# A change to a kernel

A Trainium2 kernel in Tile. Each change is traced through the code before it is run; then its result is given, and at the end why.

## The inputs

From the reference program:

~~~python
D_MODEL = 2048
BATCH = 1
SEQ = 256
DEPTH = 1
A_HEAD_DIM = 128
A_WIDTH = D_MODEL // 2
A_HEADS = A_WIDTH // A_HEAD_DIM
A_CHUNK = 64
B_HEAD_DIM = 128
B_WIDTH = D_MODEL // 2
B_HEADS = B_WIDTH // B_HEAD_DIM
Q_BLOCK = 128
D_FF = -(-(8 * D_MODEL) // (3 * 256)) * 256
N_IN = 4 * A_WIDTH + 3 * B_WIDTH + B_HEADS + 2 * D_MODEL
RMS_EPS = 1e-6
CHUNK = 64
N_META = 16
D_RWKV = 1024
RWKV_HEAD = 64
N_RWKV_HEADS = D_RWKV // RWKV_HEAD
D_DECAY_LORA = 64
D_AAA_LORA = 64
D_CONV = 1024
CONV_GROUP = 64
CONV_WIDTH = 3
LNX_EPS = 64e-5
RW_COLS = 4 * D_RWKV + D_DECAY_LORA + D_AAA_LORA
CV_COLS = 4 * D_CONV
IN_COLS = RW_COLS + CV_COLS
D_MIX = D_RWKV + D_CONV
_drawn_inputs = setup_inputs
def setup_inputs(seed=0):
    out = dict(first_inputs(seed))
    for name, value in second_inputs(seed + 1).items():
        if name != "x":
            out[name + "_2"] = value
    return out
def setup_inputs(seed=0):
    import zlib
    import numpy as np
    out = dict(_drawn_inputs(seed))
    spreads = {}
    factors = {'hgrn_norm_w': 4.455,
     'norm_mix_post': 2.983,
     'norm_ffn_pre': 3.057,
     'norm_ffn_post': 13.102,
     'w_lora_up_2': 5.448,
     'a0_2': 7.629,
     'k_k_2': 200.0,
     'k_a_2': 5.451,
     'lnx_g_2': 19.465,
     'lnx_b_2': 200.0,
     'b_fox_f': 5.033}
    for name, (base, spread) in spreads.items():
        noise = np.random.default_rng([zlib.crc32(name.encode()), seed]).standard_normal(out[name].shape)
        drawn = base * np.exp(spread * noise) if base else spread * noise
        out[name] = __import__('jax').numpy.asarray(drawn.astype(out[name].dtype))
    for name, factor in factors.items():
        out[name] = (out[name] * factor).astype(out[name].dtype)
    return out
~~~

## The kernel

This version passes the check below. Parts that the changes do not touch are left out, as marked.

~~~python
import math
from contextlib import ExitStack
import concourse.bass as bass
import concourse.tile as tile
from concourse import mybir
from concourse._compat import with_exitstack
from concourse.masks import make_identity
F32 = mybir.dt.float32
F32R = mybir.dt.float32r
U8 = mybir.dt.uint8
AF = mybir.ActivationFunctionType
ALU = mybir.AluOpType
AX = mybir.AxisListType
P = 128
D = 2048
S = 256
NM = 16
L = S + NM
KT = D // P
DFF = 5632
NH = 8
RMS_EPS = 1e-6
LNX_EPS = 64e-5
NEG = -1.0e30
WCH = 1024
# ... lines 26 to 29 left out
def bc_mid(ap, n):
    s = list(ap.shape)
    return ap.unsqueeze(1).to_broadcast([s[0], n] + s[1:])
# ... lines 33 to 41 left out
):
# ... lines 43 to 45 left out
    const = ctx.enter_context(tc.tile_pool(name="const", bufs=1))
    wpool = ctx.enter_context(tc.tile_pool(name="wpool", bufs=4))
# ... lines 48 to 50 left out
    dram = ctx.enter_context(tc.tile_pool(name="dram", bufs=1, space=bass.MemoryType.DRAM))
    def acc_bank():
        b = ps_acc.tile([P, 512], F32, name="acc")
        return b
    def mix_bank():
        b = ps_mix.tile([P, 512], F32, name="mx")
        return b
    queue = []
# ... lines 59 to 66 left out
    def pump(n):
        credit[0] = min(credit[0] + n, n)
        with ExitStack() as es:
# ... lines 70 to 72 left out
            while queue and credit[0] > 0.0:
                credit[0] -= step()
    def drain():
        while queue:
            step()
    rate = [0]
    behind = [None]
    mm_last = [None]
    def split(hi, lo, src, eng=dve):
        return (
            act.copy(hi, src),
            eng.tensor_tensor(lo, src, hi.bitcast(F32), ALU.subtract),
        )
    AHEAD = 3
    plan = []
    loaded = []
# ... lines 89 to 94 stand in the diff
            plan.append((w2, kts[k], min(ch, len(kts) - k), c0, ncol))
    def plan_cols(w2, c0, ncol, kts, width=512, ch=2):
        for c in range(c0, c0 + ncol, width):
            plan_super(w2, c, min(width, c0 + ncol - c), kts, ch)
    def load_chunk():
        w2, k0, nk, c0, ncol = plan[pos[0]]
        pos[0] += 1
        st = wpool.tile([P, WCH], F32, name="st", bufs=3)
        n = nk * ncol
        nc.sync.dma_start(
            st[:, :n].rearrange("p (k n) -> p k n", n=ncol),
            w2[k0 * P:(k0 + nk) * P, c0:c0 + ncol].rearrange("(k p) n -> p k n", p=P),
        )
        loaded.append((st[:, :n], ncol))
    def issue_chunk():
# ... lines 110 to 116 stand in the diff
            share = behind[0] is not None and queue and pos[0] % 3 == 0
            splits.append(split(wh, wl, st, pool if share else dve))
        ready.append(tuple(w.rearrange("p (k n) -> p k n", n=ncol) for w in (wh, wl)))
    def next_chunk(k0, c0, ncol):
        _, pk, nk, pc, pn = plan[pos[1]]
        assert (pk, pc, pn) == (k0, c0, ncol), (plan[pos[1]], k0, c0, ncol)
        pos[1] += 1
        while len(splits) < min(len(plan), pos[1] + AHEAD):
            issue_chunk()
        return nk, ready.pop(0)
    def feat_super(c0, ncol, nkt, hilo, n, evac):
        groups = [(m, min(P, ncol - m)) for m in range(0, ncol, P)]
        accs = [acc_bank() for _ in groups]
        k0 = 0
        while k0 < nkt:
            nk, (wh, wl) = next_chunk(k0, c0, ncol)
            ops = [hilo(k0 + k) for k in range(nk)]
            for i, ((m, mw), a) in enumerate(zip(groups, accs)):
                wide = 2 * n <= 512
                av = a[:mw, :2 * n].rearrange("p (a t) -> p a t", a=2) if wide else a[:mw, :n]
                for k in range(nk):
                    pair = ops[k]
                    first = k0 + k == 0
                    last = k0 + k == nkt - 1
                    if wide:
                        pe.matmul(av, wh[:, k, m:m + mw], pair, start=first, stop=False)
                        mm_last[0] = pe.matmul(
                            av[:, 1, :], wl[:, k, m:m + mw], pair[:, 0, :], start=False, stop=last
                        )
                    else:
                        pe.matmul(av, wh[:, k, m:m + mw], pair[:, 0, :], start=first, stop=False)
                        pe.matmul(av, wh[:, k, m:m + mw], pair[:, 1, :], start=False, stop=False)
                        mm_last[0] = pe.matmul(av, wl[:, k, m:m + mw], pair[:, 0, :], start=False, stop=last)
                if k0 + nk == nkt:
                    evac(i, av)
            k0 += nk
            pump(rate[0])
    def total(dst, ps):
        act.copy(dst, ps[:, 1, :])
        return dve.tensor_tensor(dst, ps[:, 0, :], dst, ALU.add)
# ... lines 157 to 181 stand in the diff
    ALL_KT = list(range(KT))
    plan_cols(w_in[0], 5120, 1024, ALL_KT)
    plan_cols(w_in[0], 4096, 1024, ALL_KT)
    plan_cols(w_in[0], 6144, 1032, ALL_KT, FC)
    for c in (1024, 0, 2048, 3072):
        plan_cols(w_in[0], c, 1024, ALL_KT)
    plan_cols(w_in[0], 9224, D, ALL_KT)
    plan_cols(w_in[0], 7176, D, ALL_KT)
    plan_cols(w_up_b[0], 0, D, ALL_KT[:8])
    plan_cols(w_up_a[0], 0, D, ALL_KT[:8])
    plan_cols(w_o[0], 0, D, ALL_KT)
# ... lines 193 to 199 stand in the diff
              1536, 512, 2560, 4736 + 1024, 4736 + 2048, 4736 + 3072, 4736):
        plan_super(w_in2[0], c, 512, ALL_KT)
    plan_cols(w_out[0], 0, D, OUT1_KT)
    plan_cols(w_out[0], 0, D, OUT2_KT)
    ident = const.tile([P, P], F32)
    make_identity(nc, ident)
    ones = const.tile([P, P], F32)
    dve.memset(ones, 1.0)
    eps_t = const.tile([P, 2], F32)
    dve.memset(eps_t[:, 0:1], RMS_EPS)
    dve.memset(eps_t[:, 1:2], LNX_EPS)
    eps_r = eps_t[:, 0:1]
    kpool = ctx.enter_context(tc.tile_pool(name="kpool", bufs=1, side="right"))
    mixers = ExitStack()
    cb1 = mixers.enter_context(tc.tile_pool(name="cb1", bufs=1, side="right"))
    tpool = mixers.enter_context(tc.tile_pool(name="tpool", bufs=1, side="right"))
    def T(i, dt=F32):
        t = tpool.tile([P, 2048], dt, name=f"t{i}")
        return t
    def T8(i, dt=F32):
        return T(i, dt).rearrange("p (k t) -> p k t", t=S)
# ... lines 221 to 223 left out
    scr = scr_stack.enter_context(tc.tile_pool(name="scr", bufs=2, side="right"))
    x2d = x[0]
# ... lines 226 to 228 left out
    rows = {}
# ... lines 230 to 233 left out
        rows[key] = (g, fill[g])
# ... lines 235 to 237 left out
    def pv(key, i, n=1):
        g, o = rows[key]
        return pcol[:, g, o + i:o + i + n]
# ... lines 241 to 246 left out
        for tb in range(2):
# ... lines 248 to 253 left out
    add_rows("ffn_post", r128(norm_ffn_post[0]), 0)
    add_rows("in_g", r128(norm_in_g[0]), 0)
# ... lines 256 to 259 left out
    load_x(512, 512)
    load_chunk()
    load_x(1024, 1024)
    pre_col = cb1.tile([P, 16], F32)
    b = mix_bank()
    pe.transpose(b[:, :16], pre_row, ident[:16, :16])
    hold.append(dve.tensor_copy(pre_col, b[:, :16]))
    def operand(n=S):
        t = apool.tile([P, KT, 2, n], F32R, name="opnd")
        return t
# ... lines 270 to 276 stand in the diff
            for tb in range(2):
                k = 2 * kp + j
                pe.transpose(
                    b[:, j * S + tb * P:j * S + (tb + 1) * P], xt[tb][:, k * P:(k + 1) * P], ident
                )
        bv = b.rearrange("p (k t) -> p k t", t=S)
# ... lines 283 to 289 stand in the diff
        issue_chunk()
    x_pairs = [2]
    def h_ops0(k):
        while x_pairs[0] < min(KT // 2, k // 2 + 3):
            x_pair(x_pairs[0])
            x_pairs[0] += 1
# ... lines 296 to 305 stand in the diff
        q = act.activation(dst, src, AF.Sqrt, scale=1.0 / D, bias=eps_r)
        dve.reciprocal(dst, dst)
        return q
    def spread(r2):
        dg_last[0] = dve.tensor_tensor(
            dg.rearrange("p (b t) -> p b t", t=P), bc_mid(ident, 2), bc(r2, P), ALU.mult
        )
        b = mix_bank()
        pe.matmul(b[:, :S], ones, dg, start=True, stop=True)
        return b[:, :S]
    def token_sums(b, parts):
        for tb in range(2):
            for i, t in enumerate(parts):
                pe.matmul(
                    b[:, tb:tb + 1], t[:, tb * P:(tb + 1) * P], ones[:, 0:1],
                    start=i == 0, stop=i == len(parts) - 1,
                )
    def row_scales():
        xsq = T(2)
        for tb in range(2):
            act.activation(xsq, xt[tb], AF.Square, accum_out=ssq[:, tb:tb + 1])
            yield
        inv_norm(rst, ssq)
# ... lines 329 to 339 stand in the diff
    add_rows("lb1", r128(hgrn_lb_logits[1]), 1)
    bfox = cb1.tile([P, NH], F32)
    nc.gpsimd.dma_start(bfox, b_fox_f[0].partition_broadcast(P))
    add_rows("mu", r128(mu_shift[0]), 1)
    add_rows("k_k", r128(k_k[0]), 1)
    add_rows("k_a", r128(k_a[0]), 1)
    add_rows("r_k", r_k[0].rearrange("(n a) b -> n (a b)", a=2), 1)
    add_rows("lnx_g", r128(lnx_g[0]), 1)
    add_rows("lnx_b", r128(lnx_b[0]), 1)
    for j in range(3):
        add_rows(f"conv{j}", r128(conv_w[0, j]), 1)
    cmask = cb1.tile([P, P], F32)
# ... lines 352 to 400 left out
    def params():
# ... lines 402 to 413 left out
        dve.tensor_scalar(lbt[:, 4, :], lbt[:, 3, :], -1.0, 1.0, ALU.mult, ALU.add)
        yield
    queue.append(params())
    def feat_section(c0, evac):
        for s in range(2):
            feat_super(c0 + 512 * s, 512, KT, h_ops0, S, lambda i, ps, s=s: evac(4 * s + i, ps))
    bk = T8(0)
    feat_section(5120, lambda j, ps: scaled(bk[:, j, :], ps, rr1))
    bq = T8(1)
    feat_section(4096, lambda j, ps: scaled(bq[:, j, :], ps, rr1))
    bv = T(2).rearrange("p (b n) -> p b n", n=1024)
    fz = cb1.tile([P, 5, 2, NH], F32)
    def ev_bv(s, tb, ps):
        n = min(FC, 1024 - FC * s)
        act.activation(bv[:, tb, FC * s:FC * s + n], ps[:, :n], AF.Copy, scale=rst[:, tb:tb + 1])
        if n < FC:
# ... lines 430 to 436 stand in the diff
    oa = T8(10)
    def pipeline(stages, n):
        for t in range(n + len(stages) - 1):
            for i in reversed(range(len(stages))):
                if 0 <= t - i < n:
                    stages[i](t - i)
                    yield
    exp_last = [None]
    def fox():
        dve.tensor_tensor(fz[:, 0], fz[:, 0], bc_mid(bfox, 2), ALU.add)
        act.activation(fz[:, 1], fz[:, 0], AF.Abs)
        act.activation(fz[:, 2], fz[:, 1], AF.Exp, scale=-1.0)
        act.activation(fz[:, 3], fz[:, 2], AF.Ln, bias=1.0)
        dve.tensor_scalar(fz[:, 4], fz[:, 0], 0.0, None, ALU.min)
        dve.tensor_tensor(fz[:, 4], fz[:, 4], fz[:, 3], ALU.subtract)
        yield
        b = mix_bank()
        for tb in range(2):
# ... lines 455 to 488 left out
        def turn(hd):
            lg = lgs.pop(hd)
            b = mix_bank()
            for j in range(3):
                pe.transpose(b[:, j * P:(j + 1) * P], lg[:, j * P:(j + 1) * P], ident)
            pt = pts[hd] = scr.tile([P, 3 * P], F32, name="pt", tag="pt")
            act.copy(pt, b[:, :3 * P])
# ... lines 496 to 527 left out
    hgrn_last = [None]
    def hgrn():
# ... lines 530 to 537 left out
        for g in range(2):
            hs = slice(4 * g, 4 * g + 4)
            bsc = None
            for lev in [128, 64, 32] + LEVELS:
# ... lines 542 to 549 left out
                lo = slice(0, lev)
                hi = slice(lev, 2 * lev) if lev == 128 else slice(lev - 1, 2 * lev)
# ... lines 552 to 605 left out
            for tb in range(2):
# ... lines 607 to 616 left out
                for h in range(4):
                    act.activation(on[:, h, :], b[:, h * P:(h + 1) * P], AF.Square, accum_out=st8[:, h:h + 1])
                hgrn_last[0] = act.activation(st8[:, 4:8], st8[:, 0:4], AF.Sqrt, scale=1.0 / P, bias=eps_r)
                dve.reciprocal(st8[:, 8:12], st8[:, 4:8])
                dve.tensor_tensor(on, b.rearrange("p (h n) -> p h n", n=P), bc(st8[:, 8:12], P), ALU.mult)
                yield
                b2 = mix_bank()
                for h in range(4):
                    pe.transpose(b2[:, h * P:(h + 1) * P], on[:, h, :], ident)
                ts = slice(tb * P, (tb + 1) * P)
                dve.scalar_tensor_tensor(
                    oa[:, hs, ts], b2.rearrange("p (h n) -> p h n", n=P), pv("hnw", 0),
                    ga_s[:, hs, ts], ALU.mult, ALU.mult,
                )
                yield
# ... lines 632 to 639 stand in the diff
    def ev_ag(j, ps):
        z = scr.tile([P, S], F32, name="z")
        scaled(z, ps, rr1)
# ... lines 643 to 849 stand in the diff
        b = mix_bank()
        for k in range(8):
            pe.transpose(b[:, k * NM:(k + 1) * NM], mrow[:, (8 * q + k) * P:(8 * q + k + 1) * P], ident[:NM, :NM])
        act.copy(mcol[:, 8 * q:8 * q + 8, :], b[:, :8 * NM].rearrange("p (k t) -> p k t", t=NM))
    msqt = msc[:, 1, :].rearrange("p (k t) -> p k t", t=NM)
    act.activation(msqt, mcol, AF.Square)
    mred = msc[:, 2, :NM]
    dve.tensor_reduce(mred, msqt.rearrange("p k t -> p t k"), AX.X, ALU.add)
    bm = mix_bank()
    pe.matmul(bm[:, :NM], ones, mred, start=True, stop=True)
# ... lines 860 to 869 stand in the diff
        n = L - t0
        if z is None:
            z = rw.tile([P, L], F32, name="z", bufs=2)
        dve.tensor_tensor(z[:, :n], ps, rr3[:, t0:], ALU.mult)
        om, mu = omu[:, mi:mi + 1], pv("mu", mi)
        if t0 == 0:
            act.activation(dst, z, AF.Copy, scale=om)
            dve.scalar_tensor_tensor(dst[:, 1:], z[:, :L - 1], mu, dst[:, 1:], ALU.mult, ALU.add)
        else:
            o = NM - t0
            act.activation(dst, z[:, o:n], AF.Copy, scale=om)
            dve.scalar_tensor_tensor(dst, z[:, o - 1:n - 1], mu, dst, ALU.mult, ALU.add)
    T14 = NM - 2
    def sec(c0, t0, evac):
        feat_super(c0, 512, KT, x_ops(t0), L - t0, evac)
    def k_proj(hf, ops, z):
        kT = kpool.tile([P, 4, L], F32, name="k")
        feat_super(1024 + 512 * hf, 512, KT, ops, L,
# ... lines 888 to 911 stand in the diff
    kT = k_proj(0, x_ops0, z_scr)
    drain()
    feat_super(4096, P, KT, x_ops(0), L, ev_lora)
    scr_stack.close()
    mixers.close()
    b2stack = ExitStack()
    mixpool = b2stack.enter_context(tc.tile_pool(name="mixpool", bufs=1, side="right"))
    mixt = mixpool.tile([P, KT, S], F32, name="mixt")
    rwstack = ExitStack()
    rw = rwstack.enter_context(tc.tile_pool(name="rw", bufs=1, side="right"))
    def r4(name, n=L, tag=""):
        t = rw.tile([P, 4, L], F32, name=name, tag=tag or name)
        return t[:, :, :n]
    def conv_half(hf):
# ... lines 926 to 966 left out
    def g_proj(hf):
        def ev(i, ps):
            g = rw.tile([P, S], F32, name="g", bufs=2)
            f = 4 * hf + i
            ev_shift(mixt[:, f, :], 24 + f, ps, T14)
            act.activation(g, mixt[:, f, :], AF.Sigmoid)
            pool.tensor_tensor(mixt[:, f, :], mixt[:, f, :], g, ALU.mult)
# ... lines 974 to 976 left out
    def rwkv(hf, kT, src):
# ... lines 978 to 1008 left out
        act.activation(tmp, tmp, AF.Exp, scale=-0.5)
        yield 0.6
        ein = r4("ein")
        act.activation(ein, sw, AF.Exp, scale=-EMH)
# ... lines 1013 to 1015 left out
        act.activation(sw, sw, AF.Exp, scale=EMH)
# ... lines 1017 to 1107 left out
        X = r4("X", tag="kk").rearrange("p a t -> p (a t)")[:72, :1024].rearrange("p (s t) -> p s t", t=32)
# ... lines 1109 to 1315 left out
        for _ in norm0:
# ... lines 1317 to 1352 left out
    for hf in range(2):
        if hf == 1:
            kT = k_proj(1, x_ops(0), lambda: None)
            drain()
        src = {}
# ... lines 1358 to 1368 left out
    def mix_ops(k):
        if k in (8, 9):
            ops = x0[:, k - 8]
        else:
            ops = mo[:, k]
        if k not in OUT1_KT:
            return ops
        while len(cut) < min(12, OUT1_KT.index(k) // 2 * 2 + 6):
            j = OUT1_KT[len(cut)]
            if j != 8:
                split_pair(mo[:, j:j + 2], mixt[:, j:j + 2, :])
            cut.extend((j, j + 1))
        return ops
    xt2 = [mixt[:, 8:12, :], mixt[:, 12:16, :], mixt[:, 0:4, :], rw.tile([P, 4, S], F32, name="x3", tag="u")]
    def x_cols(tb, s):
        return xt2[2 * tb + s // 2][:, 2 * (s % 2):2 * (s % 2) + 2, :].rearrange("p a t -> p (a t)")
    def ev_part(s, tb, ps):
        if s == 0 and tb == 0:
            for i in range(4):
# ... lines 1388 to 1394 stand in the diff
    nc.gpsimd.dma_start(gfr, norm_f_g.partition_broadcast(P))
    fs = rw.tile([P, 2, 8], F32, name="fs")
    def ev_out(s, tb, ps):
        xs = x_cols(tb, s)
        dve.tensor_tensor(xs, xs, ps, ALU.add)
        sqj = rw.tile([P, 512], F32, name="sqj", tag="s2", bufs=2)
        act.activation(sqj, xs, AF.Square, accum_out=fs[:, tb, s:s + 1])
        if s < 2 + tb:
            pool.tensor_tensor(xs, xs, gfr[:, 512 * s:512 * s + 512], ALU.mult)
    def finish_rows(tb):
        dve.tensor_reduce(fs[:, tb, 4:5], fs[:, tb, 0:4], AX.X, ALU.add)
        act.activation(fs[:, tb, 5:6], fs[:, tb, 4:5], AF.Sqrt, scale=1.0 / D, bias=eps_r)
        dve.reciprocal(fs[:, tb, 6:7], fs[:, tb, 5:6])
        rs = fs[:, tb, 6:7]
        for s in (0, 3, 1, 2):
            xs = x_cols(tb, s)
            if s >= 2 + tb:
                dve.scalar_tensor_tensor(xs, xs, rs, gfr[:, 512 * s:512 * s + 512], ALU.mult, ALU.mult)
            elif s == 1:
                act.activation(xs, xs, AF.Copy, scale=rs)
            else:
                dve.tensor_scalar(xs, xs, rs, None, ALU.mult)
        for hf in range(2):
            (nc.sync, nc.scalar)[hf].dma_start(
                out[0, tb * P:(tb + 1) * P, 1024 * hf:1024 * hf + 1024],
# ... lines 1420 to 1426 stand in the diff
            a = acc_bank()
            for k in OUT2_KT:
                if k % 2 == 0 and tb == 0:
                    chunks[s, k] = next_chunk(k, 512 * s, 512)[1]
                wh, wl = (w[:, k % 2, :] for w in chunks[s, k - k % 2])
                hi, lo = (mix_ops(k)[:, i, tb * P:(tb + 1) * P] for i in range(2))
                pe.matmul(a, hi, wh, start=k == OUT2_KT[0], stop=False)
                pe.matmul(a, lo, wh, start=False, stop=False)
                pe.matmul(a, hi, wl, start=False, stop=k == OUT2_KT[-1])
            ev_out(s, tb, a)
# ... lines 1437 to 1446 left out
_OUT_SHAPE = (1, S, D)
def kernel(**inputs):
# ... lines 1449 to 1453 left out
    for name in _INS:
        a = _np.ascontiguousarray(inputs[name])
        arrays[f"in_{name}_dram"] = a
        args.append(
            nc.dram_tensor(f"in_{name}_dram", a.shape, mybir.dt.from_np(a.dtype), kind="ExternalInput").ap()
        )
    args.append(nc.dram_tensor("out_0_dram", _OUT_SHAPE, F32, kind="ExternalOutput").ap())
# ... lines 1461 to 1464 left out
~~~

## The check

Each version is built for the chip and then run in the instruction-level simulator with its race detector on. The run must end, and the outputs must be finite and agree with the reference within bounds. A version can fail by a data race, a semaphore race, a deadlock, NaN or inf, wrong values, a read of memory that it has not written, or a refusal by the build. The simulator fills memory that was never written with NaN and refuses most reads of bytes that still belong to an earlier tile. Tile gives a tile its slot at its first write; tiles of one tag take their slots in the order in which the code first writes them, while other ready work may be reordered; a deadlock over slots is found when the kernel is built.

## Change 1, to the kernel above

~~~diff
--- before.py
+++ after.py
@@ -89,6 +89,7 @@
     ready = []
     splits = []
     hold = []
+    spare = []
     pos = [0, 0]
     def plan_super(w2, c0, ncol, kts, ch=2):
         for k in range(0, len(kts), ch):
@@ -110,7 +111,11 @@
         if not loaded:
             load_chunk()
         st, ncol = loaded.pop(0)
-        wh, wl = (wpool.tile([P, WCH], F32R, name=name)[:, :st.shape[1]] for name in ("wh", "wl"))
+        if spare:
+            t = T(spare.pop(0), F32R)
+            wh, wl = (t[:, i * WCH:i * WCH + st.shape[1]] for i in range(2))
+        else:
+            wh, wl = (wpool.tile([P, WCH], F32R, name=name)[:, :st.shape[1]] for name in ("wh", "wl"))
         with ExitStack() as es:
             while hold:
                 es.enter_context(tc.issue_after(hold.pop().ins))
@@ -157,25 +162,42 @@
     def scaled(dst, ps, row):
         total(dst, ps)
         dve.tensor_tensor(dst, dst, row, ALU.mult)
-    def tok_super(c0, kts, hilo, evac, ncol=512):
-        accs = [acc_bank()[:, :ncol] for _ in range(2)]
+    def tok_super(c0, kts, hilo, evac, ncol=512, head=0, tail=0, hook=None):
+        width = min(ncol, 512)
+        ch = 1024 // ncol if ncol > 512 else 2
+        keys = [(tb, h) for tb in range(2) for h in range(ncol // width)]
+        accs = {key: acc_bank()[:, :width] for key in keys}
         nkt = len(kts)
-        k0 = 0
-        while k0 < nkt:
-            nk, (wh, wl) = next_chunk(kts[k0], c0, ncol)
-            ops = [hilo(kts[k0 + k]) for k in range(nk)]
-            for tb, a in enumerate(accs):
-                for k in range(nk):
-                    hi, lo = (ops[k][:, i, tb * P:(tb + 1) * P] for i in range(2))
-                    first = k0 + k == 0
-                    last = k0 + k == nkt - 1
-                    pe.matmul(a, hi, wh[:, k, :], start=first, stop=False)
-                    pe.matmul(a, lo, wh[:, k, :], start=False, stop=False)
-                    pe.matmul(a, hi, wl[:, k, :], start=False, stop=last)
-            k0 += nk
+        n = -(-nkt // ch)
+        got = {}
+        def run(key, ci):
+            tb, h = key
+            if ci not in got:
+                got[ci] = next_chunk(kts[ci * ch], c0, ncol)
+            nk, (wh, wl) = got[ci]
+            a = accs[key]
+            for k in range(nk):
+                j = ci * ch + k
+                hi, lo = (hilo(kts[j], tb)[:, i, tb * P:(tb + 1) * P] for i in range(2))
+                wk, wm = (w[:, k, h * width:(h + 1) * width] for w in (wh, wl))
+                pe.matmul(a, hi, wk, start=j == 0, stop=False)
+                pe.matmul(a, lo, wk, start=False, stop=False)
+                mm_last[0] = pe.matmul(a, hi, wm, start=False, stop=j == nkt - 1)
+        for key in keys:
+            for ci in range(head):
+                run(key, ci)
+                if hook:
+                    hook("head", key, ci)
+        for ci in range(head, n - tail):
+            for key in keys:
+                run(key, ci)
             pump(rate[0])
-        for tb, a in enumerate(accs):
-            evac(tb, a)
+        for key in keys:
+            for ci in range(n - tail, n):
+                run(key, ci)
+                if hook:
+                    hook("tail", key, ci - n + tail)
+            evac(key[0], accs[key], key[1])
     FC = 344
     OUT1_KT = list(range(8, KT)) + list(range(4))
     OUT2_KT = list(range(4, 8))
@@ -193,7 +215,7 @@
     for c in range(0, DFF, 512):
         plan_super(w_ffn_in[0], c, 512, ALL_KT)
         plan_super(w_ffn_in[0], DFF + c, 512, ALL_KT)
-    plan_cols(w_ffn_down[0], 0, D, list(range(DFF // P)))
+    plan_cols(w_ffn_down[0], 0, D, list(range(DFF // P)), 1024, 1)
     plan_super(w_in2[0], 1024, 512, ALL_KT)
     plan_super(w_in2[0], 4096, P, ALL_KT, 8)
     for c in (0, 2048, 3072, 3584, 4224 + 1024, 4224 + 2048, 4224 + 3072, 4224,
@@ -270,7 +292,6 @@
     def split_pair(t, src):
         return split(t[:, :, 0, :], t[:, :, 1, :], src)
     ah = operand()
-    xT_sb = [T8(0), T8(1)]
     def x_pair(kp):
         b = mix_bank()
         for j in range(2):
@@ -283,7 +304,6 @@
         h = scr.tile([P, 2, S], F32, name="hq", tag="lg")
         dve.tensor_tensor(h, bv, bc(pre_col[:, 2 * kp:2 * kp + 2], S), ALU.mult)
         hold[:] = split_pair(ah[:, 2 * kp:2 * kp + 2], h)
-        act.copy(xT_sb[kp // 4][:, 2 * (kp % 4):2 * (kp % 4) + 2, :], bv)
     issue_chunk()
     for kp in range(2):
         x_pair(kp)
@@ -296,10 +316,11 @@
         return h_ops(k)
     def h_ops(k):
         return ah[:, k]
+    def h_tok(k, tb):
+        return ah[:, k]
     ssq = cb1.tile([P, 2], F32)
     rst = cb1.tile([P, 2], F32)
     rr1 = cb1.tile([P, S], F32, name="rr1")
-    xT_dram = dram.tile([2, P, 8, S], F32, name="xT_dram")
     dg = cb1.tile([P, S], F32)
     dg_last = [None]
     def inv_norm(dst, src):
@@ -329,11 +350,6 @@
         for _ in range(2):
             yield
         act.copy(rr1, spread(rst))
-        while x_pairs[0] < KT // 2:
-            yield
-        for i in range(2):
-            nc.scalar.dma_start(xT_dram[i], xT_sb[i])
-        yield
     queue.append(row_scales())
     rate[0] = 1
     add_rows("lb0", r128(hgrn_lb_logits[0]), 1)
@@ -430,7 +446,7 @@
             act.activation(fz[:, 0, tb, :], ps[:, n:], AF.Copy, scale=rst[:, tb:tb + 1])
     for s in range(3):
         tok_super(
-            6144 + FC * s, list(range(KT)), h_ops, lambda tb, ps, s=s: ev_bv(s, tb, ps), ncol=FC
+            6144 + FC * s, ALL_KT, h_tok, lambda tb, ps, h, s=s: ev_bv(s, tb, ps), ncol=FC
         )
     crep = T8(8)
     ob = T8(9)
@@ -632,8 +648,8 @@
     queue.append(hgrn())
     for s in range(2):
         tok_super(
-            2048 + 512 * s, list(range(KT)), h_ops,
-            lambda tb, ps, s=s: act.activation(
+            2048 + 512 * s, ALL_KT, h_tok,
+            lambda tb, ps, h, s=s: act.activation(
                 va[:, tb, 512 * s:512 * s + 512], ps, AF.Copy, scale=rst[:, tb:tb + 1]
             ),
         )
@@ -643,207 +659,203 @@
         act.activation(ga_s[:, j, :], z, AF.Sigmoid)
         pool.tensor_tensor(ga_s[:, j, :], ga_s[:, j, :], z, ALU.mult)
     feat_section(3072, ev_ag)
-    def gate_tiles(i0, i1, c0):
-        t = [T8(i0), T8(i1)]
-        for s in range(4):
-            feat_super(
-                c0 + 512 * s, 512, KT, h_ops, S,
-                lambda i, ps, s=s: scaled(t[s // 2][:, (4 * s + i) % 8, :], ps, rr1),
-            )
-        return t
-    gb_t = gate_tiles(0, 1, 9224)
+    def cols(s, n=512):
+        return slice(n * s, n * s + n)
+    gb_t = [T(0), T(1)]
+    for s in range(4):
+        tok_super(
+            9224 + 512 * s, ALL_KT, h_tok,
+            lambda tb, ps, h, s=s: act.activation(gb_t[tb][:, cols(s)], ps, AF.Copy, scale=rst[:, tb:tb + 1]),
+        )
     up = {}
     def pre_b():
         up["b"] = [T4(3), T4(5)]
         for q in range(4):
             ks = slice(2 * q, 2 * q + 2)
             split_pair(up["b"][q // 2][:, 2 * (q % 2):2 * (q % 2) + 2], ob[:, ks, :])
+            yield
+            g = gb_t[q // 2][:, cols(q % 2, 1024)]
             with tc.issue_after(hgrn_last[0].ins):
-                act.activation(gb_t[0][:, ks, :], gb_t[0][:, ks, :], AF.Sigmoid)
-            yield
-            with tc.issue_after(hgrn_last[0].ins):
-                act.activation(gb_t[1][:, ks, :], gb_t[1][:, ks, :], AF.Sigmoid)
+                act.activation(g, g, AF.Sigmoid)
             yield
     drain()
     queue.append(pre_b())
-    ga_t = gate_tiles(2, 8, 7176)
+    ga_t = [T(2), T(8)]
+    def ev_ga(s, tb, ps):
+        with tc.issue_after(hgrn_last[0].ins):
+            act.activation(ga_t[tb][:, cols(s)], ps, AF.Sigmoid, scale=rst[:, tb:tb + 1])
+    for s in range(4):
+        tok_super(7176 + 512 * s, ALL_KT, h_tok, lambda tb, ps, h, s=s: ev_ga(s, tb, ps))
     drain()
-    def ev_up(tiles, j, ps):
-        t = tiles[j // 8][:, j % 8, :]
-        y = scr.tile([P, S], F32, name="z")
-        total(y, ps)
-        dve.tensor_tensor(t, t, y, ALU.mult)
     def pre_a():
         for q in range(4):
             ks = slice(2 * q, 2 * q + 2)
             split_pair(up["a"][q // 2][:, 2 * (q % 2):2 * (q % 2) + 2], oa[:, ks, :])
-            act.activation(ga_t[0][:, ks, :], ga_t[0][:, ks, :], AF.Sigmoid)
             yield
-            act.activation(ga_t[1][:, ks, :], ga_t[1][:, ks, :], AF.Sigmoid)
-            yield
-    def up_section(key, evac):
-        t = up[key]
-        for s in range(4):
-            feat_super(512 * s, 512, 8, lambda k: t[k // 4][:, k % 4], S,
-                       lambda i, ps, s=s: evac(4 * s + i, ps))
+    def up_ops(key):
+        return lambda k, tb: up[key][k // 4][:, k % 4]
     up_a = operand()
     up["a"] = [up_a[:, 0:4], up_a[:, 4:8]]
     queue.append(pre_a())
-    up_section("b", lambda j, ps: ev_up(gb_t, j, ps))
+    def ev_ub(s, tb, ps):
+        g = gb_t[tb][:, cols(s)]
+        dve.tensor_tensor(g, g, ps, ALU.mult)
+    for s in range(4):
+        tok_super(512 * s, ALL_KT[:8], up_ops("b"), lambda tb, ps, h, s=s: ev_ub(s, tb, ps))
     drain()
     scr_stack.close()
     scr = scr_stack.enter_context(tc.tile_pool(name="scr2", bufs=2, side="right"))
     mg = [T4(i) for i in (3, 4, 5, 6)]
-    res = [T8(7), T8(9)]
-    for i in range(2):
-        nc.scalar.dma_start(res[i], xT_dram[i])
-    def ev_merge(j, ps):
-        t = ga_t[j // 8][:, j % 8, :]
-        y = scr.tile([P, S], F32, name="y", tag="sq", bufs=4)
-        total(y, ps)
-        dve.tensor_tensor(t, t, y, ALU.mult)
-        pool.tensor_tensor(t, t, gb_t[j // 8][:, j % 8, :], ALU.add)
-        split_pair(mg[j // 4][:, j % 4:j % 4 + 1], t.unsqueeze(1))
-    up_section("a", ev_merge)
-    def boundary(y_tiles, wkey, nkey, sxx_in, opnd, col0, rnext, sxx_out):
-        acc = scr.tile([P, S], F32, name="sacc", bufs=1)
-        last = []
-        late = []
-        def tile_of(tiles, j, n=1):
-            return tiles[j // 8][:, j % 8:j % 8 + n, :]
-        def products(j):
-            y, r = tile_of(y_tiles, j)[:, 0], tile_of(res, j)[:, 0]
-            t = acc2 if j == 0 else scr.tile([P, 2, S], F32, name="sq2", bufs=2)
-            dve.tensor_tensor(t[:, 1, :], y, r, ALU.mult)
-            act.activation(t[:, 0, :], y, AF.Square)
-            if j > 0:
-                pool.tensor_tensor(acc2, acc2, t, ALU.add)
-        def sums(t, first, final):
-            for tb in range(2):
-                pe.matmul(
-                    last[tb][:, 0:1], t[:, tb * P:(tb + 1) * P], ones[:, 0:1], start=first, stop=final
-                )
-        def ev(j, ps):
-            sq = acc if j == 0 else scr.tile([P, S], F32, name="sq", bufs=4)
-            y = tile_of(y_tiles, j)[:, 0]
-            total(y, ps)
-            q = act.activation(sq, y, AF.Square)
-            if j == 0:
+    xr = [T(7), T(9)]
+    for tb in range(2):
+        nc.scalar.dma_start(xr[tb], x2d[tb * P:(tb + 1) * P, :])
+    def row_of(vec):
+        t = T(10)
+        nc.gpsimd.dma_start(t, vec.partition_broadcast(P))
+        return t
+    wrow = row_of(norm_mix_post[0])
+    def turn4(src):
+        b = mix_bank()
+        for i in range(4):
+            pe.transpose(b[:, i * P:(i + 1) * P], src[:, i * P:(i + 1) * P], ident)
+        return b.rearrange("p (k t) -> p k t", t=P)
+    def tok(tb, c0=0):
+        return slice(c0 + tb * P, c0 + tb * P + P)
+    def ev_merge(s, tb, ps):
+        t = ga_t[tb][:, cols(s)]
+        dve.tensor_tensor(t, t, ps, ALU.mult)
+        pool.tensor_tensor(t, t, gb_t[tb][:, cols(s)], ALU.add)
+        queue.append(turn_merged(s, tb))
+    def turn_merged(s, tb):
+        b = turn4(ga_t[tb][:, cols(s)])
+        split(mg[s][:, :, 0, tok(tb)], mg[s][:, :, 1, tok(tb)], b)
+        yield
+    for s in range(4):
+        tok_super(512 * s, ALL_KT[:8], up_ops("a"), lambda tb, ps, h, s=s: ev_merge(s, tb, ps))
+    def norm_join(yw, wrow, gkey, opnd, col0, sxx_in, sxx_out):
+        sy = cb1.tile([P, 2, 6], F32, name="sy")
+        sq = cb1.tile([P, 2, 8], F32, name="sq")
+        rt = cb1.tile([P, 2], F32, name="rt")
+        def ev(tb, i, ps):
+            j = scr.tile([P, 512], F32, name="junk", bufs=2)
+            q = act.activation(j, ps, AF.Square, accum_out=sy[:, tb, i:i + 1])
+            if i == 0 and tb == 0:
                 with tc.issue_after(q.ins):
                     act.preload_act_table(AF.Sqrt)
-            if j >= KT - 4:
-                if not late:
-                    last.extend((mix_bank(), mix_bank()))
-                    sums(acc, True, False)
-                else:
-                    sums(late[-1][2], False, False)
-                late.append((j, y, sq))
-                return
-            act.activation(y, y, AF.Copy, scale=pv(wkey, j))
-            queue.append(gather(j, sq))
-        def gather(j, sq):
-            products(j)
-            if j > 0:
-                pool.tensor_tensor(acc, acc, sq, ALU.add)
-            yield
-        rows = {}
-        def finish():
-            sums(late[-1][2], False, True)
-            for tb in range(2):
-                q = act.activation(
-                    rt[:, tb:tb + 1], last[tb][:, 0:1], AF.Sqrt, scale=1.0 / D, bias=eps_r
-                )
-            dve.reciprocal(rt, rt)
-            rows["ps"] = spread(rt)
-            hold[:] = [q, dg_last[0]]
-            for j, y, _ in late:
-                dve.tensor_scalar(y, y, pv(wkey, j), None, ALU.mult)
-            rows["sb"] = scr.tile([P, S], F32, name="rr", bufs=1)
-            queue.append(next_scale())
-        def merge(k0, n, eng, row):
-            y, r = tile_of(y_tiles, k0, n), tile_of(res, k0, n)
-            dve.tensor_tensor(y, y, bc_mid(row, n), ALU.mult)
-            eng.tensor_tensor(r, r, y, ALU.add)
-            for i in range(n):
-                w = pv(nkey, k0 + i)
-                h, l_ = (opnd[:, k0 + i, a, col0:col0 + S] for a in range(2))
-                act.activation(h, r[:, i, :], AF.Copy, scale=w)
-                dve.scalar_tensor_tensor(l_, r[:, i, :], w, h.bitcast(F32), ALU.mult, ALU.subtract)
-        done = [0]
-        def ops(k):
-            while done[0] < min(KT, k + 6 - k % 2):
-                k0 = done[0]
-                if k0 == 0:
-                    merge(0, 1, dve, rows["ps"])
-                    merge(1, 1, dve, rows["ps"])
-                    act.copy(rows["sb"], rows["ps"])
-                else:
-                    merge(k0, 2, dve if k0 < 4 else pool, rows["sb"])
-                    if k0 == 4:
-                        for j in range(KT - 4, KT):
-                            products(j)
-                done[0] += 2
-            return opnd[:, k]
-        def next_scale():
-            b = mix_bank()
-            with tc.issue_after(mm_last[0].ins):
-                for i in range(2):
-                    token_sums(b[:, 2 * i:2 * i + 2], [acc2[:, i, :]])
-            dve.tensor_tensor(sxx_out, rt, b[:, 0:2], ALU.mult)
-            dve.scalar_tensor_tensor(sxx_out, b[:, 2:4], 2.0, sxx_out, ALU.mult, ALU.add)
+            if i == 3:
+                act.activation(rt[:, tb:tb + 1], sy[:, tb, 3:4], AF.Sqrt, scale=1.0 / D, bias=sy[:, tb, 5:6])
+                y = dve.tensor_tensor(yw(tb, 3), ps, wrow[:, cols(3)], ALU.mult)
+                r = dve.reciprocal(rt[:, tb:tb + 1], rt[:, tb:tb + 1])
+                return r
+            dve.tensor_tensor(yw(tb, i), ps, wrow[:, cols(i)], ALU.mult)
+            products(tb, i)
+            if i == 2:
+                dve.tensor_reduce(sy[:, tb, 4:5], sy[:, tb, 0:3], AX.X, ALU.add)
+                dve.tensor_scalar(sy[:, tb, 5:6], sy[:, tb, 4:5], 1.0 / D, RMS_EPS, ALU.mult, ALU.add)
+        def products(tb, i):
+            j = scr.tile([P, 512], F32, name="junk", bufs=2)
+            act.activation(j, yw(tb, i), AF.Square, accum_out=sq[:, tb, i:i + 1])
+            j = scr.tile([P, 512], F32, name="junk2", bufs=1)
+            dve.scalar_tensor_tensor(
+                j, yw(tb, i), 1.0, xr[tb][:, cols(i)], ALU.mult, ALU.mult, accum_out=sq[:, tb, 4 + i:5 + i]
+            )
+        joined = [0, 0]
+        turned = [0, 0]
+        def join(tb):
+            c = joined[tb]
+            joined[tb] += 1
+            if c == 3:
+                products(tb, 3)
+            x_ = xr[tb][:, cols(c)]
+            return dve.scalar_tensor_tensor(x_, yw(tb, c), rt[:, tb:tb + 1], x_, ALU.mult, ALU.add)
+        def turn(tb):
+            c = turned[tb]
+            turned[tb] += 1
+            if joined[tb] <= c:
+                join(tb)
+            b = turn4(xr[tb][:, cols(c)])
+            for i in range(4):
+                k = 4 * c + i
+                hi, lo = (opnd[:, k, a, tok(tb, col0)] for a in range(2))
+                act.activation(hi, b[:, i, :], AF.Copy, scale=pv(gkey, k))
+                dve.scalar_tensor_tensor(lo, b[:, i, :], pv(gkey, k), hi.bitcast(F32), ALU.mult, ALU.subtract)
+        def need(k, tb, ahead=2):
+            while turned[tb] <= min(3, (k + ahead) // 4):
+                turn(tb)
+        def sums():
+            while min(turned) < 4:
+                yield
+            tot = scr.tile([P, 2, 2], F32, name="tot", bufs=1)
+            dve.tensor_reduce(tot[:, 0, :], sq[:, :, 0:4], AX.X, ALU.add)
+            dve.tensor_reduce(tot[:, 1, :], sq[:, :, 4:8], AX.X, ALU.add)
+            dve.tensor_tensor(sxx_out, rt, tot[:, 0, :], ALU.mult)
+            dve.scalar_tensor_tensor(sxx_out, tot[:, 1, :], 2.0, sxx_out, ALU.mult, ALU.add)
             dve.tensor_tensor(sxx_out, sxx_out, rt, ALU.mult)
             dve.tensor_tensor(sxx_out, sxx_out, sxx_in, ALU.add)
-            inv_norm(rt, sxx_out)
-            yield
-            act.copy(rnext, spread(rt))
-            yield
-        return ev, finish, ops, done
-    rr2 = cb1.tile([P, S], F32, name="rr2", tag="rr1")
+        return ev, join, turn, need, sums
     ssq1 = cb1.tile([P, 2], F32)
     ssq2 = cb1.tile([P, 2], F32)
-    rt = cb1.tile([P, 2], F32)
-    acc2 = cb1.tile([P, 2, S], F32)
-    yt = [T8(0), T8(1)]
+    rst2 = cb1.tile([P, 2], F32)
+    rst3 = cb1.tile([P, 2], F32)
     fo = operand()
-    ev, fin, f_ops, _ = boundary(yt, "mix_post", "ffn_pre", ssq, fo, 0, rr2, ssq1)
+    y_t = [T(0), T(1)]
+    ev, join, turn, need, sums = norm_join(
+        lambda tb, i: y_t[tb][:, cols(i)], wrow, "ffn_pre", fo, 0, ssq, ssq1
+    )
+    def ev_o(s, tb, ps):
+        ev(tb, s, ps)
+        if s == 3:
+            for _ in range(2):
+                join(tb)
+    def early(what, key, ci):
+        if what == "tail" and key[0] == 1 and ci == 1:
+            turn(0)
+        if what == "head" and key[0] == 0 and ci == 1:
+            turn(1)
     for s in range(4):
-        feat_super(512 * s, 512, KT, lambda k: mg[k // 4][:, k % 4], S,
-                   lambda i, ps, s=s: ev(4 * s + i, ps))
-    fin()
-    hid = [T8(i) for i in (3, 4, 5, 6, 8, 10)]
+        if s == 3:
+            spare[:] = [2, 8]
+        tok_super(
+            512 * s, ALL_KT, lambda k, tb: mg[k // 4][:, k % 4], lambda tb, ps, h, s=s: ev_o(s, tb, ps),
+            tail=3 if s == 3 else 0, hook=early,
+        )
+    def scale2():
+        yield from sums()
+        inv_norm(rst2, ssq1)
+        yield
+    hid = {}
+    def hid_at(k):
+        if k // 8 not in hid:
+            hid[k // 8] = T8((3, 4, 5, 6, 2, 8)[k // 8])
+        return hid[k // 8][:, k % 8]
+    def f_ops(k, tb):
+        need(k, tb)
+        return fo[:, k]
+    def turn_hid(s, tb, t):
+        b = turn4(t)
+        k = 4 * s
+        hid_at(k)
+        act.copy(hid[k // 8][:, k % 8:k % 8 + 4, tok(tb)], b)
+        yield
     for s in range(DFF // 512):
-        sg = scr.tile([P, 4, S], F32, name="sg", tag="sg", bufs=1)
-        def ev_gate(i, ps):
-            scaled(sg[:, i, :], ps, rr2)
-            act.activation(sg[:, i, :], sg[:, i, :], AF.Silu)
-            pool.tensor_tensor(sg[:, i, :], sg[:, i, :], rr2, ALU.mult)
-        def ev_hid(i, ps):
-            j = 4 * s + i
-            h = hid[j // 8][:, j % 8, :]
-            total(h, ps)
-            dve.tensor_tensor(h, h, sg[:, i, :], ALU.mult)
-        feat_super(512 * s, 512, KT, f_ops, S, ev_gate)
-        feat_super(DFF + 512 * s, 512, KT, f_ops, S, ev_hid)
-    hq = []
-    hpos = [0, 0]
-    HN = DFF // P // 2
-    def hid_ops(k):
-        if k % 2 == 0:
-            while hpos[0] < min(4 * HN, hpos[1] + 3):
-                c = hpos[0] % HN
-                hh = scr.tile([P, 2, 2, S], F32R, name="hh", bufs=3)
-                split_pair(hh, hid[c // 4][:, 2 * (c % 4):2 * (c % 4) + 2, :])
-                hq.append(hh)
-                hpos[0] += 1
-            hpos[1] += 1
-            hq[:] = hq[-3:] if len(hq) > 3 else hq
-        return hq[max(0, len(hq) - 1 - (hpos[0] - hpos[1]))][:, k % 2]
+        sg = {}
+        def ev_gate(tb, ps, h):
+            sg[tb] = scr.tile([P, 512], F32, name="sg")
+            act.activation(sg[tb], ps, AF.Silu, scale=rst2[:, tb:tb + 1])
+        def ev_hid(tb, ps, h):
+            t = scr.tile([P, 512], F32, name="ht")
+            dve.scalar_tensor_tensor(t, ps, rst2[:, tb:tb + 1], sg[tb], ALU.mult, ALU.mult)
+            queue.append(turn_hid(s, tb, t))
+        if s == 0:
+            queue.append(scale2())
+        tok_super(512 * s, ALL_KT, f_ops, ev_gate, head=3 if s == 0 else 0, hook=early)
+        if s == 0:
+            drain()
+        tok_super(DFF + 512 * s, ALL_KT, f_ops, ev_hid)
     xo = operand(L)
     rr3 = const.tile([P, L], F32)
-    yt = [T8(0), T8(1)]
-    ev, fin, x_ops0, merged = boundary(yt, "ffn_post", "in_g", ssq1, xo, NM, rr3[:, NM:], ssq2)
-    mrow = T(2)[:NM, :]
-    msc = scr.tile([P, 4, S], F32, name="msc", tag="sg", bufs=1)
+    mrow = T(0)[:NM, :]
+    msc = scr.tile([P, 4, S], F32, name="msc", tag="hh", bufs=3)
     mcol = msc[:, 0, :].rearrange("p (k t) -> p k t", t=NM)
     nc.scalar.dma_start(mrow, meta_tokens)
     for q in range(2):
@@ -860,10 +872,48 @@
     inv_norm(rr3[:, :NM], bm[:, :NM])
     dve.tensor_tensor(mcol, mcol, bc(pv("in_g", 0, KT), NM), ALU.mult)
     split_pair(xo[:, :, :, :NM], mcol)
-    for s in range(4):
-        feat_super(512 * s, 512, DFF // P, hid_ops, S,
-                   lambda i, ps, s=s: ev(4 * s + i, ps))
-    fin()
+    HN = DFF // P // 2
+    hq = {}
+    hpos = [0]
+    def hid_ops(k, tb, s):
+        p = HN * s + k // 2
+        while hpos[0] < min(2 * HN, p + 2):
+            c = hpos[0] % HN
+            hq[hpos[0]] = scr.tile([P, 2, 2, S], F32R, name="hh", bufs=3)
+            hid_at(2 * c)
+            split_pair(hq[hpos[0]], hid[c // 4][:, 2 * (c % 4):2 * (c % 4) + 2, :])
+            hpos[0] += 1
+        return hq[p][:, k % 2]
+    drain()
+    wrow = row_of(norm_ffn_post[0])
+    yd = [T(0), T(1)]
+    ev, join, turn, need, sums = norm_join(
+        lambda tb, i: yd[i // 2].rearrange("p (b n) -> p b n", n=1024)[:, tb, cols(i % 2)],
+        wrow, "in_g", xo, NM, ssq1, ssq2,
+    )
+    def ev_down(s, tb, ps, h):
+        ev(tb, 2 * s + h, ps)
+        if s == 1 and h == 1:
+            for _ in range(2):
+                join(tb)
+    def early_down(what, key, ci):
+        if key == (1, 1) and ci == 0:
+            turn(0)
+    for s in range(2):
+        tok_super(
+            1024 * s, list(range(DFF // P)), lambda k, tb, s=s: hid_ops(k, tb, s),
+            lambda tb, ps, h, s=s: ev_down(s, tb, ps, h), ncol=1024, tail=2 if s == 1 else 0, hook=early_down,
+        )
+    def scale3():
+        yield from sums()
+        inv_norm(rst3, ssq2)
+        act.copy(rr3[:, NM:], spread(rst3))
+        yield
+    def x_ops0(k):
+        for tb in range(2):
+            need(k, tb)
+        return xo[:, k]
+    queue.append(scale3())
     def x_ops(t0):
         return lambda k: xo[:, k, :, t0:]
     def ev_shift(dst, mi, ps, t0, z=None):
@@ -888,24 +938,14 @@
                    lambda i, ps: ev_shift(kT[:, i, :], 8 + 4 * hf + i, ps, 0, z()))
         return kT
     x2_dram = dram.tile([2, 2, P, 1024], F32, name="x2tok")
-    def turn_residual():
+    def keep_residual():
         for hf in range(2):
-            while merged[0] < 8 * hf + 8:
-                yield 2.0
             for tb in range(2):
-                xs = T(3 + tb)[:, 1024 * hf:1024 * hf + 1024].rearrange("p (q n) -> p q n", q=2)
-                for q in range(2):
-                    b = mix_bank()
-                    for i in range(4):
-                        pe.transpose(
-                            b[:, i * P:(i + 1) * P], res[hf][:, 4 * q + i, tb * P:(tb + 1) * P], ident
-                        )
-                    act.copy(xs[:, q, :], b)
-                    yield
-                nc.scalar.dma_start(x2_dram[tb, hf], xs.rearrange("p q n -> p (q n)"))
-    queue.append(turn_residual())
+                nc.scalar.dma_start(x2_dram[tb, hf], xr[tb][:, 1024 * hf:1024 * hf + 1024])
+        yield
+    queue.append(keep_residual())
     lt = kpool.tile([P, L], F32, name="lt")
-    z_scr = lambda: scr.tile([P, L], F32, name="z", tag="sq2", bufs=2)
+    z_scr = lambda: scr.tile([P, L], F32, name="z", tag="junk", bufs=2)
     def ev_lora(i, ps):
         ev_shift(lt, 32, ps, 0, z_scr())
         act.activation(lt[0:64, :], lt[0:64, :], AF.Tanh)
@@ -1388,7 +1428,7 @@
                 nc.scalar.dma_start(xt2[i].rearrange("p a t -> p (a t)"), x2_dram[i // 2, i % 2])
         dve.tensor_tensor(x_cols(tb, s), x_cols(tb, s), ps, ALU.add)
     for s in range(4):
-        tok_super(512 * s, OUT1_KT, mix_ops, lambda tb, ps, s=s: ev_part(s, tb, ps))
+        tok_super(512 * s, OUT1_KT, lambda k, tb: mix_ops(k), lambda tb, ps, h, s=s: ev_part(s, tb, ps))
     drain()
     split_pair(mo[:, 4:8], mixt[:, 4:8, :])
     gfr = rw.tile([P, D], F32, name="gfr", tag="AR")
@@ -1420,7 +1460,7 @@
                 xt2[2 * tb + hf].rearrange("p a t -> p (a t)"),
             )
     for s in range(2):
-        tok_super(512 * s, OUT2_KT, mix_ops, lambda tb, ps, s=s: ev_out(s, tb, ps))
+        tok_super(512 * s, OUT2_KT, lambda k, tb: mix_ops(k), lambda tb, ps, h, s=s: ev_out(s, tb, ps))
     chunks = {}
     for tb in range(2):
         for s in range(2, 4):
~~~

### Trace

1. Hunks in order.
 - `spare` list; `issue_chunk` may take `T(i, F32R)` halves instead of `wh`/`wl`.
 - `tok_super` rewritten: keys `(tb, h)`, `head`, `tail`, `hook`.
 - The down plan uses width 1024, ch 1.
 - `xT_sb` and `xT_dram` removed; `row_scales` shortened.
 - Both gates and both up projections become token-major in t0, t1, t2, t8.
 - `xr` in t7, t9; `wrow` in t10.
 - `norm_join` replaces `boundary`.
 - `hid` moves to t3, t4, t5, t6, t2, t8; `msc` uses tag "hh"; `z_scr` uses tag "junk".
 - `keep_residual` replaces `turn_residual`, without its wait on `merged`.

2. Do the plan and `next_chunk` agree? For FC=344, `ch` is 2, one h, `kts[ci*2]`, as planned. Up has 8 k tiles, so n=4. OUT1 has 12, n=6, with the keys `plan_super` stores. Down has ncol 1024, `ch = 1024 // 1024 = 1`, 44 chunks of `1*1024 = WCH` elements. `accs` then holds four banks, the number `feat_super` already takes for four groups. All assertions match.

3. Weight slots in the output projection, s=3, tail=3. `next_chunk(ci)` issues up to ci+3. At entry chunks 0..2 are issued, so chunk 3 takes t2 and chunk 4 takes t8. Chunks 5, 6, 7, 8, 9, 10 take wpool's four slots in order. Chunks 5, 6, 7 stay live until key (1,0), three of four slots. Chunk 9 needs chunk 5's slot, freed by matmul (1,0,5), which needs only chunk 5 and `mg`. No cycle there.

4. Gate s=0, head=3. Chunks 8, 9, 10 stay live until key (1,0). Chunk 12 needs 8's slot, while its copy is traced before the turns that fill `fo` for k=4. In strict trace order ACT would stand at 12's copy while PE needs `fo` for matmul 10, ahead of the matmul that frees 8. Is that a deadlock? Slots are taken at first write and other ready work may pass. The turns depend on `xr`, `rt` and mix banks, never on chunk 12. Matmul (1,0,8) needs `turn(1)` and chunk 8 only. The dependence graph has no cycle.

5. Who last used t2 and t8 before the spare? `turn_merged` reads `ga_t`. Its last two generators enter after up-a s=3; at one or two steps each, four pumps finish them, within o s=0. `mg[3]` is first read at k=12, chunk 6, after those pumps. Hid groups 4 and 5 reuse t2 and t8 at FFN s=8 and s=10, long after chunks 3 and 4 are consumed.

6. Other T reuse. t10 was `oa`, read by `pre_a`, drained before `row_of`. t9 was `ob`, read by `pre_b`, drained. `y_t` follows `gb_t`, last read in `ev_merge`. `mrow` on t0 follows all joins of the first norm; `yd[0]` follows the transposes of `mrow`. The second `wrow` follows all `ev_o` calls. `gb_t[1]` is now written from s=0 rather than s=2, while hgrn may be queued; whether a queued part still reads t1 rests on lines left out.

7. `norm_join` arithmetic. For i=3, Sqrt(sum3/D + (sum012/D + eps)), then reciprocal: the norm factor. `products` for i<3 runs in `ev`, before any join; for c=3, `join` calls `products(tb, 3)` before overwriting `xr`. `sxx_out = rt*(rt*Σyw² + 2Σyw·x) + sxx_in`, which is Σ(x + rt·yw)². All eight `sq` columns are written before the sums. The ordinary reading of `accum_out` on `scalar_tensor_tensor` is a sum; its exact reduction is not shown and the Trainium skill does not say.

8. Is `rst2` written before gate s=0 evacuates? `sums()` waits for `min(turned) == 4`. At ci=5, k=10 gives (10+2)//4 = 3, so both sides turn fully. The pump after ci=5 runs the sums and `inv_norm` in one step, since no yield separates them. `evac` comes after ci=7. Written first.

9. `turn(0)` in the o tail fires at key (1,0), ci=6, after `ev_o` for tb 0 wrote `rt[:, 0:1]` and joined two columns. `turn(1)` fires in the gate head after ev_o for tb 1. `need(k, tb)` guards every `fo` column: k=2 forces turn 1, k=6 turn 2, k=10 turn 3. Each matmul reads only its own tb half.

10. Down. `p = 22*s + k//2`; hh pairs reach p+1, so two are live within three slots. Middle trip k=20: p=10, pairs 10 and 11. At the s=0 end, p=21 issues 22, c=0. At the last trips k=42 and 43 share p=43, so tail=2 holds one pair. c=21 gives `hid[5]`, columns 2:4, matching k=42 and 43. `drain()` before it completes every `turn_hid`. `msc` is read out before hh tiles cycle.
 `ev_down` gives i = 2s+h, 0..3 per tb. `yd[i // 2]` with (tb, half) gives eight distinct 512-wide slices.

11. `rr3` in k_proj(0). `need` completes turns at k=10; the pump after chunk 5 runs scale3 through `act.copy(rr3[:, NM:], ...)`. The evacuation is at chunk 7. Ordered by Tile's tracking.

12. Removed wait: `while merged[0] < 8*hf+8`. `keep_residual` copies `xr` to DRAM at its first step. Could it precede joins of columns 2 and 3? It is queued behind `scale3`, which yields until all turns are traced, and a turn implies its join. If `step` serves the head, it runs after the joins; if it rotated, it would copy old columns. The body of `step` is left out, and a plain list named `queue` with head service is the ordinary form. `drain()` runs before `mixers.close()`. The DRAM layout `[tb, hf]` matches `xt2[2*tb + hf]`.

13. Operands. `turn4` gives one PSUM bank; `split` and `turn` give DVE one PSUM input each. GpSimd's `ga_t += gb_t` is SBUF only. ACT's first read and DVE's read of the same bank are serialised by Tile's bank tracking. ScalarE takes `scale` and `bias` as [128,1] pointers, as the Trainium skill's ScalarE page allows.
 Space in scr2: junk 4, junk2 2, sg 4, ht 4, hh 12 KiB plus `tot`, about the previous total; cb1 loses `acc2`. No real growth.

14. Weighing. No certain fault was met. The riskiest access is the `keep_residual` read of `xr`, closed by its place behind `queue.append(scale3())` with `while min(turned) < 4`, provided the queue serves its head. Next are the held weight chunks, closed by tail and head of 3 within four slots. The forecast is a pass.

Verdict before the run: it passes the check (chance of passing: 77 in 100).

### Result

The version passed the check. It also gave the right result on a Trainium2 chip.

## Why change 1 passed

A near version read memory that it had not written, or went out of bounds:

~~~text
RuntimeError: Attempt to read data for sbuf tensor rr3_9807 (id: 1502) accessed memory that's partially uninitialized
~~~

From that version to this one:

~~~diff
--- before.py
+++ after.py
@@ -793,5 +793,4 @@
             dve.tensor_tensor(sxx_out, sxx_out, rt, ALU.mult)
             dve.tensor_tensor(sxx_out, sxx_out, sxx_in, ALU.add)
-            yield
         return ev, join, turn, need, sums
     ssq1 = cb1.tile([P, 2], F32)
@@ -909,5 +908,4 @@
         yield from sums()
         inv_norm(rst3, ssq2)
-        yield
         act.copy(rr3[:, NM:], spread(rst3))
         yield
~~~

The rows that `k_proj(0, x_ops0, z_scr)` reads are the tightest point. Its `ev_shift` multiplies by `rr3[:, t0:]` with t0 = 0, so all of `rr3` must be written when chunk 7 evacuates. Columns 0 to 15 come earlier from `inv_norm(rr3[:, :NM], bm[:, :NM])`; the rest come only from `act.copy(rr3[:, NM:], spread(rst3))` in the queued `scale3`.

`need(k, tb)` completes the turns at k = 10, in chunk 5. `feat_super` calls `evac` inside chunk 7, before that chunk's `pump`, so only the pumps after chunks 5 and 6 remain. In this version the step that leaves `while min(turned) < 4` runs on through the sums, `inv_norm(rst3, ssq2)` and the copy.

The near version has a `yield` after the sums and another after `inv_norm`. At one step per pump (`rate[0] = 1` is the last printed setting; the body of `step` is left out) the two pumps reach only `inv_norm`. The evacuation is then traced before the copy, and the simulator reports `rr3_9807` as "partially uninitialized", which fits the written first 16 columns. The deciding rule comes from the code: a queued write must be traced before its reader. Tile derives dependencies from traced accesses, so it cannot order a read behind a later-traced write.

The trace in hindsight. The forecast was right. Step 11 decided it: turns complete at k = 10, the copy is traced in the pump after chunk 5, and the evacuation is at chunk 7. Step 8 made the same count for `rst2` and named the absent yield. Steps 11 and 12 rested on the left-out body of `step` serving the head; step 6 left the early write of t1 to unseen lines; step 7 took `accum_out` as a sum. The pass settles that these did no harm here. It also settles that the held chunks of steps 3 and 4 do not deadlock in the build.

To carry over. When a queued generator writes a tile that a later evacuation reads, count its yields after its last precondition against the pumps traced before that evacuation, noting that `feat_super` evacuates before its last pump.
